# Gated multi-branch attention layer with memory heads, output projection and layer normalisation

A Trainium2 kernel in raw Bass, and a series of changes to it. Each change is traced through the code, then its result is given.

Weights come in slabs of 8 pieces, each of two 128-row tiles, and the sync engine loads the pieces into the four slots of `raw`. For each piece the scalar engine copies `raw` to a float32r high half, in `split` (`hi`) for all but the last four pieces, the vector engine subtracts to get the low half (`lo`), and the tensor engine sums three products into the two banks `acc`. The stationary operands are split in the same way by `stat_part`, from the memory into `b_hl` and from the input into `x_hl`. Attention, gating and normalisation steps run as jobs between the pieces of later slabs. Semaphores order everything: `w_landed`, `hi_ready`, `lo_ready` and `piece_used` carry the weight ring, and `stat_hi` and `stat_lo` carry the stationary operands.

## The inputs

The reference program's inputs, by name, type and shape:

~~~text
x: float32 [1, 256, 2048]
mem: float32 [1, 256, 2048]
positions: int32 [1, 256]
w_in: float32 [2048, 7186]
cmp_pos_k: float32 [32, 128]
w_cmp1_k: float32 [32, 128, 128]
w_cmp2_k: float32 [128, 128]
cmp_pos_v: float32 [32, 128]
w_cmp1_v: float32 [32, 128, 128]
w_cmp2_v: float32 [128, 128]
w_mem_kv: float32 [2048, 1024]
w_out: float32 [2048, 2048]
ln_gain: float32 [2048]
ln_bias: float32 [2048]
~~~

## The kernel

This version passes the check below. Parts that the changes do not touch are left out, as marked.

~~~python
from contextlib import ExitStack
import concourse.bass as bass
from concourse import mybir
from concourse.alu_op_type import AluOpType as ALU
F32 = mybir.dt.float32
F32R = mybir.dt.float32r
I32 = mybir.dt.int32
ACT = mybir.ActivationFunctionType
AX_X = mybir.AxisListType.X
P = 128
S = 256
T = S // P
D = 2048
KT = D // P
COLS = 512
HEADS = 6
GROUP = 3
BRANCHES = 3
MEM_HEADS = 4
N_CMP = (S - 32) // 16 + 1
CMP_LEN = 32
CMP_STRIDE = 16
CMP_PAD = 16
GATES = HEADS * BRANCHES
PIECE_KT = 2
PIECES = KT // PIECE_KT
RING = 4
SCALE = float(P) ** -0.5
ALPHA = 2.0 ** 0.25
EPS = 1e-5
# ... lines 31 to 33 left out
SLABS = OUT0 + D // COLS
C_MASK = 0
C_CMASK = C_MASK + 3 * P
C_NONE = C_CMASK + 16 * T
C_ID = C_NONE + T
C_INV = C_ID + P
C_SUMG = C_INV + P // 2
C_SUM4 = C_SUMG + GATES
C_ALL = C_SUM4 + 32
TWO_PI = (201 / 2 ** 5, 253 / 2 ** 17, 170 / 2 ** 25, 3.968374e-09)
PI_BELOW = 3.1415925
ROUND = 12582912.0
G_MEMK, G_QMEM, G_CMP, G_SEL, G_WIN, G_HEAD = 0, 2, 4, 6, 7, 8
G_Z = G_HEAD + 2 * HEADS
U_HEAD = MEM_HEADS
UNITS = U_HEAD + 4 * HEADS
class Count:
    def __init__(self, engine, semaphore):
        self.engine, self.semaphore, self.base, self.n = engine, semaphore, 0, 0
    def mark(self, instruction):
        instruction.then_inc(self.semaphore, 1)
        self.n += 1
    def wait(self):
        self.engine.wait_ge(self.semaphore, self.base + self.n)
    def loop(self, turn, per_turn):
        self.entry, self.per_turn = self.base + self.n, per_turn
        self.base, self.n = self.entry + turn * per_turn, 0
    def end_loop(self, turns):
        assert self.n == self.per_turn, self.n
        self.base, self.n = self.entry + turns * self.per_turn, 0
def build(nc, w, x_t, mem_t, x, w_gate, positions, consts, cmp_pos, w1_k, w1_v, w2, gain, bias, out):
    with ExitStack() as ctx:
        def sb(name, shape, dt=F32):
            return ctx.enter_context(nc.sbuf_tensor(name, shape, dt))
        def bank(name):
            return ctx.enter_context(nc.psum_tensor(name, [P, 512], F32))
        def sem(name):
            return ctx.enter_context(nc.semaphore(name))
# ... lines 72 to 121 left out
        wg_raw = sb("wg_raw", [P, KT, GATES])
        wg_hl = sb("wg_hl", [P, KT, 2, GATES], F32R)
        logits_t = probs[0:2 * GATES, 1, 0:S]
        gates = sb("gates", [P, T, GATES])
        waiter = sb("waiter", [P, 1])
        top = sb("top", [P, 2, T])
        shift = sb("shift", [P, 2, T])
        total = sb("total", [P, 2, T])
        weight = sb("weight", [P, 2, T])
        stats = sb("stats", [P, T, 4, 6])
        moments = sb("moments", [P, T, 2])
        rstd = sb("rstd", [P, T])
        power = sb("power", [P, T])
        start_up = sb("start_up", [P, 1])
        spread = sb("spread", [P, T])
        centre = sb("centre", [P, T])
        acc = [bank(f"acc{t}") for t in range(T)]
        score = [bank(f"score{e}") for e in range(2)]
        xpose = [bank(f"xpose{e}") for e in range(2)]
        mixed = [bank(f"mixed{e}") for e in range(2)]
        w_landed = [sem(f"w_landed{i}") for i in range(RING)]
        first_tile_landed = sem("first_tile_landed")
        first_tile_hi = sem("first_tile_hi")
        first_tile_lo = sem("first_tile_lo")
        mem_landed = [sem(f"mem_landed{i}") for i in range(PIECES)]
        x_landed = [sem(f"x_landed{i}") for i in range(4)]
        con_landed = sem("con_landed")
        w1_landed = sem("w1_landed")
        res_landed = sem("res_landed")
        affine_landed = sem("affine_landed")
        out_landed = sem("out_landed")
        hi_ready = sem("hi_ready")
        lo_ready = sem("lo_ready")
        piece_used = sem("piece_used")
        first_done = sem("first_done")
        last_done = sem("last_done")
        acc_free = sem("acc_free")
        y_free = sem("y_free")
        stat_hi = sem("stat_hi")
        stat_lo = sem("stat_lo")
        wg_hi = sem("wg_hi")
        wg_lo = sem("wg_lo")
        logits_done = sem("logits_done")
        logits_taken = sem("logits_taken")
        gates_done = sem("gates_done")
# ... lines 167 to 193 left out
        gt_hi = sem("gt_hi")
        gt_lo = sem("gt_lo")
        moments_ready = sem("moments_ready")
        rstd_ready = sem("rstd_ready")
        centre_ready = sem("centre_ready")
        pow_ready = sem("pow_ready")
        scaled = sem("scaled")
        rows_ready = sem("rows_ready")
        gain_done = sem("gain_done")
        last_rows_ready = sem("last_rows_ready")
        dve_step = sem("dve_step")
        act_step = sem("act_step")
        block = ctx.enter_context(nc.Block())
        @block.sync
        def _(sp):
            def slab(s, first=False, before=None, after=None):
                for j in range(PIECES):
                    if before:
                        before(j)
                    if not (first and j < RING):
                        sp.wait_ge(lo_ready, PIECES * s + j - RING + 1)
                    if first and j == 0:
                        sp.dma_start(raw[:, 0, 0], w[0, :, 0, :]).then_inc(first_tile_landed, 16)
                        sp.dma_start(raw[:, 0, 1:], w[0, :, 1:PIECE_KT, :]).then_inc(w_landed[0], 16)
                        continue
                    sp.dma_start(raw[:, j % RING], w[s, :, j * PIECE_KT:(j + 1) * PIECE_KT, :]
                                 ).then_inc(w_landed[j % RING], 16)
                    if after:
                        after(j)
            def mem_part(j):
                ks = slice(PIECE_KT * j, PIECE_KT * (j + 1))
                sp.dma_start(mem_raw[:, ks, :], mem_t[:, ks, :]).then_inc(mem_landed[j], 16)
            def x_part(j):
                if j < 4:
                    ks = slice(4 * j, 4 * (j + 1))
                    sp.dma_start(x_raw[:, ks, :], x_t[:, ks, :]).then_inc(x_landed[j], 16)
            def w1_part(w1, source):
                def part(j):
                    ls = slice(CMP_LEN // PIECES * j, CMP_LEN // PIECES * (j + 1))
                    sp.dma_start(w1[:, ls, :], source[:, ls, :]).then_inc(w1_landed, 16)
                return part
            slab(MEM_K, first=True, before=mem_part)
            sp.dma_start(con[:], consts[:, :]).then_inc(con_landed, 16)
            sp.dma_start(pos_i[:], positions[:, :]).then_inc(con_landed, 16)
            sp.dma_start(cpos[:], cmp_pos[:, :, :]).then_inc(con_landed, 16)
            sp.dma_start(w2_sb[:], w2[:, :, :]).then_inc(con_landed, 16)
            sp.dma_start(wg_raw[:], w_gate[:, :, :]).then_inc(con_landed, 16)
            slab(MEM_V, after=x_part)
            slab(Q_MEM)
            sp.wait_ge(stat_lo, PIECES + 4)
            slab(KV_CMP, after=w1_part(w1k, w1_k))
            slab(KV_SEL, after=w1_part(w1v, w1_v))
            with nc.Fori(KV_WIN, SLABS, engines=(sp.engine,)) as s:
                slab(s)
            for t in range(T):
                for c in (0, 1, 3, 2):
                    sp.wait_ge(*((last_rows_ready, t + 1) if c == 3 else (rows_ready, 3 * t + c + 1)))
                    sp.dma_start(out[t * P:(t + 1) * P, c * COLS:(c + 1) * COLS],
                                 res[:, t, c * COLS:(c + 1) * COLS]).then_inc(out_landed, 16)
            sp.wait_ge(out_landed, 16 * 4 * T)
        @block.gpsimd
        def _(pool):
            nc.gpsimd.memset(power[:], -0.5).then_inc(pow_ready, 1)
            nc.gpsimd.memset(area_c[:], 0.0).then_inc(zeroed, 1)
            pool.wait_ge(pow_ready, 1)
            for t in range(T):
                pool.wait_ge(moments_ready, t + 1)
                nc.gpsimd.tensor_tensor(rstd[:, t:t + 1], spread[:, t:t + 1], power[:, t:t + 1], ALU.pow)\
                    .then_inc(rstd_ready, 1)
                part = res[:, t, 3 * COLS:]
                pool.wait_ge(scaled, t + 1)
                nc.gpsimd.tensor_tensor(part, part, gain_sb[:, 3 * COLS:], ALU.mult).then_inc(gain_done, 1)
                pool.wait_ge(gain_done, t + 1)
                nc.gpsimd.tensor_tensor(part, part, bias_sb[:, 3 * COLS:], ALU.add).then_inc(last_rows_ready, 1)
        @block.tensor
        def _(pe):
            def slab(s, stationary, jobs=None, before=None, first=False, accs_by_vector=None):
                jobs = jobs or {}
                for j in range(PIECES):
                    if before:
                        before(j)
                    if not (first and j == 0):
                        pe.wait_ge(lo_ready, PIECES * s + j + 1)
                    for t in range(T):
                        if j == 0 and not first:
                            if accs_by_vector is None:
                                pe.wait_ge(acc_free, T * (s - 1) + t + 1)
                            else:
                                pe.wait_ge(y_free, T * accs_by_vector + t + 1)
                        for k in range(j * PIECE_KT, (j + 1) * PIECE_KT):
                            if first and j == 0 and t == 0:
                                pe.wait_ge(*((first_tile_lo, 1) if k == 0 else (lo_ready, 1)))
                            for a, b in ((0, 0), (0, 1), (1, 0)):
                                mm = nc.tensor.matmul(
                                    acc[t][:], stationary[:, a, k, t * P:(t + 1) * P],
                                    split[:, j % RING, b, k % PIECE_KT, :],
                                    start=(k == 0 and a + b == 0), stop=(k == KT - 1 and a == 1))
                        if t == T - 1:
                            mm.then_inc(piece_used, 1)
                        elif j == PIECES - 1:
                            mm.then_inc(first_done, 1)
                        if j + t / 2 in jobs:
                            jobs[j + t / 2]()
            def xposes(group, sources, wait=None):
                if wait:
                    pe.wait_ge(*wait)
                for i, source in enumerate(sources):
                    tr = nc.tensor.transpose(xpose[group % 2][:, i * P:(i + 1) * P], source, ident)
                tr.then_inc(xpose_done, 1)
            def scores(n, e, q_t, k_t, kind, free=True):
                if free:
                    pe.wait_ge(pt_ready, n - 1)
                o = score[e]
                if kind == "causal":
                    parts = ((0, o[:, 0:P], k_t[:, 0:P]), (1, o[:, P:3 * P], k_t))
                elif kind == "full":
                    parts = ((0, o[:, 0:S], k_t), (1, o[:, S:2 * S], k_t))
                else:
                    parts = ((0, o[:, 0:N_CMP], k_t), (1, o[:, 16:16 + N_CMP], k_t))
                for t, dst, k in parts:
                    mm = nc.tensor.matmul(dst, q_t[:, t * P:(t + 1) * P], k, start=True, stop=True)
                mm.then_inc(scores_done, 1)
            def probs_transpose(n, e, kind):
                pe.wait_ge(probs_ready, n + 1)
                if kind == "cmp":
                    for t in range(T):
                        tr = nc.tensor.transpose(score[e][0:N_CMP, t * P:(t + 1) * P],
                                                 probs[:, e, 16 * t:16 * t + N_CMP], ident)
                else:
                    for to, i in enumerate((0, 1, 2) if kind == "causal" else (0, 2, 1, 3)):
                        tr = nc.tensor.transpose(score[e][:, to * P:(to + 1) * P],
                                                 probs[:, e, i * P:(i + 1) * P], ident)
                tr.then_inc(pt_done, 1)
            def mix(n, e, into, v, kind, start=True, stop=True):
                pe.wait_ge(pt_ready, n + 1)
                o = mixed[into]
                if kind == "cmp":
                    mm = nc.tensor.matmul(o[:, 0:S], v, probs_t[0:N_CMP, e, 0:S], start=start, stop=stop,
                                          skip_group_check=True)
                else:
                    late = P if kind == "causal" else 0
                    nc.tensor.matmul(o[:, 0:S], v(0), probs_t[:, e, 0:S], start=start, stop=False,
                                     skip_group_check=True)
                    mm = nc.tensor.matmul(o[:, late:S], v(1), probs_t[:, e, S:2 * S - late], start=False, stop=stop,
                                          skip_group_check=True)
                mm.then_inc(pv_done, 1)
            def four(group, free):
                pe.wait_ge(con_landed, 16 * 5)
                pe.wait_ge(acc_free, T * (four_slab[group] + 1))
                for b in range(2):
                    xposes(group + b, [nat[:, t, (2 * b + i) * P:(2 * b + i + 1) * P]
                                       for i in range(2) for t in range(T)],
                           (xpose_out, group + b - 1) if free else None)
            four_slab = {G_MEMK: MEM_K, G_QMEM: Q_MEM, G_CMP: KV_CMP}
            slab(MEM_K, b_hl, before=lambda j: pe.wait_ge(stat_lo, j + 1), first=True)
            slab(MEM_V, b_hl, {1.5: lambda: four(G_MEMK, False)})
            def x_quarter(j):
                if j % 2 == 0:
                    pe.wait_ge(stat_lo, PIECES + j // 2 + 1)
            slab(Q_MEM, x_hl, before=x_quarter)
            def gate_logits():
                pe.wait_ge(wg_lo, 1)
                for k in range(KT):
                    for a in range(2):
                        mm = nc.tensor.matmul(mixed[0][0:2 * GATES, 0:S], wg_hl[:, k].rearrange("p b g -> p (b g)"),
                                              x_hl[:, a, k, :], start=(k + a == 0), stop=(k == KT - 1 and a == 1))
                mm.then_inc(logits_done, 1)
            def gate_sum():
                pe.wait_ge(logits_taken, 1)
                for t in range(T):
                    mm = nc.tensor.matmul(mixed[1][:, t * GATES:(t + 1) * GATES], logits_t[:, t * P:(t + 1) * P],
                                          con[0:2 * GATES, C_SUMG:C_SUMG + GATES], start=True, stop=True)
                mm.then_inc(gates_done, 1)
            slab(KV_CMP, x_hl, {1.5: lambda: four(G_QMEM, True), 3.5: gate_logits, 5.5: gate_sum})
            def mem_scores(n):
                pe.wait_ge(xpose_out, G_QMEM + 2)
                scores(n, n % 2, mem_q_t[:, n], mem_k_t[:, n], "full", free=n > 1)
            def mem_mix(n):
                pe.wait_ge(gates_tanh, 1)
                if n > 1:
                    pe.wait_ge(out_taken, n - 1)
                mix(n, n % 2, n % 2, lambda k: mem_v[:, k, n, :], "full")
            mem_transpose = lambda n: probs_transpose(n, n % 2, "full")
            slab(KV_SEL, x_hl, {
# ... lines 378 to 381 left out
                6: lambda: mem_mix(2), 6.5: lambda: mem_mix(3)})
            def branch_keys(group, count):
                pe.wait_ge(roped, count)
                xposes(group, [rot[:, t, i, :] for i in range(2) for t in range(T)], (xpose_out, group - 1))
            slab(KV_WIN, x_hl, {2.5: lambda: branch_keys(G_SEL, 1)})
            def compress_hidden():
                pe.wait_ge(w1_landed, 16 * 2 * PIECES)
                pe.wait_ge(blocks_ready, 1)
                pe.wait_ge(out_taken, MEM_HEADS)
# ... lines 391 to 397 left out
            def compress_sum():
                pe.wait_ge(partial_taken, 1)
                for which in range(2):
                    mm = nc.tensor.matmul(mixed[which][:, 0:2 * CMP_PAD], partial[:, which],
                                          con[:, C_SUM4:C_SUM4 + 32], start=True, stop=True)
                mm.then_inc(hid_done, 1)
            def compress_out():
                pe.wait_ge(hid_ready, 1)
                nc.tensor.matmul(mixed[0][:, 0:2 * CMP_PAD], w2_sb[:, 0, :], hid[:, 0, :], start=True, stop=True)
                for g in range(2):
                    mm = nc.tensor.matmul(mixed[1][0:N_CMP, g * P:(g + 1) * P],
                                          hid[:, 1, g * CMP_PAD:g * CMP_PAD + N_CMP], w2_sb[:, 1, :],
                                          start=True, stop=True)
                mm.then_inc(cmp_done, 1)
# ... lines 412 to 417 left out
                    def head_xposes():
                        pe.wait_ge(roped, 3 + h)
                        sources = (nat[:, 0, 0:P], nat[:, 1, 0:P], rot[:, 0, 0, :], rot[:, 1, 0, :],
                                   rot[:, 0, 1, :], rot[:, 1, 1, :], rot[:, 0, 2, :], rot[:, 1, 2, :])
                        for b in range(2):
                            pe.wait_ge(xpose_out, group + b - 1)
                            for i in range(4):
                                tr = nc.tensor.transpose(xpose[b][:, i * P:(i + 1) * P], sources[4 * b + i], ident)
                            tr.then_inc(xpose_done, 1)
                    def nsa_scores(e):
                        pe.wait_ge(xpose_out, group + 2)
                        scores(unit + e, e, head_t[:, 1], nsa_k_t[:, e, g], "causal")
                    def nsa_mix(e):
                        if e == 0:
                            pe.wait_ge(cmp_ready, 1)
                            pe.wait_ge(out_taken, MEM_HEADS + 2 * h)
                        mix(unit + e, e, 0, lambda k: nsa_v[:, e, k, g], "causal", start=(e == 0), stop=False)
                    def moba_scores():
                        scores(unit + 2, 0, head_t[:, 2], head_t[:, 3], "causal")
                    def cmp_scores():
                        scores(unit + 3, 1, head_t[:, 0], cmp_k_t[:, g, 0:N_CMP], "cmp")
                    def moba_mix():
                        mix(unit + 2, 0, 1, lambda k: nat[:, k, 3 * P:4 * P], "causal")
                    def cmp_mix():
                        mix(unit + 3, 1, 0, cmp_v[:, g], "cmp", start=False)
# ... lines 443 to 465 left out
            def gated_quarter(j):
                if j % 2 == 0:
                    pe.wait_ge(gt_lo, 2 * (j // 2) + 2)
# ... lines 469 to 471 left out
            for t in range(T):
                pe.wait_ge(y_free, T * (SLABS - 2 - OUT0) + t + 1)
                for j in range(PIECES):
                    if t == 0:
                        pe.wait_ge(lo_ready, PIECES * (SLABS - 1) + j + 1)
                    for k in range(j * PIECE_KT, (j + 1) * PIECE_KT):
                        for a, b in ((0, 0), (0, 1), (1, 0)):
                            mm = nc.tensor.matmul(acc[t][:], b_hl[:, a, k, t * P:(t + 1) * P],
                                                  last_slot(j)[:, b, k % PIECE_KT, :],
                                                  start=(k == 0 and a + b == 0), stop=(k == KT - 1 and a == 1))
                mm.then_inc(last_done, 1)
        @block.scalar
        def _(act):
            def hi(s, j, first=False):
                act.wait_ge(w_landed[j % RING], 16 * (PIECES // RING * s + j // RING + 1))
                if not (first and j < RING):
                    act.wait_ge(piece_used, PIECES * s + j - RING + 1)
                nc.scalar.activation(split[:, j % RING, 0], raw[:, j % RING], ACT.Copy).then_inc(hi_ready, 1)
            def slab(s, jobs=None, first=False):
                for j in range(PIECES):
                    hi(s, j, first)
                    if jobs and j in jobs:
                        jobs[j]()
            def take(s, place):
                act.wait_ge(first_done, s + 1)
                nc.scalar.activation(place(0), acc[0][:], ACT.Copy).then_inc(acc_free, 1)
                act.wait_ge(piece_used, PIECES * (s + 1))
                nc.scalar.activation(place(1), acc[1][:], ACT.Copy).then_inc(acc_free, 1)
            def xpose_take(group, place):
                act.wait_ge(xpose_done, group + 1)
                nc.scalar.activation(place, xpose[group % 2][:], ACT.Copy).then_inc(xpose_out, 1)
            def four(group, place):
                for b in range(2):
                    xpose_take(group + b, place[:, 2 * b:2 * b + 2].rearrange("p a t -> p (a t)"))
            def exps(n, e, kind):
                act.wait_ge(max_ready, n + 1)
                src = score[e] if kind == "full" else probs[:, e]
                spans = {"causal": ((0, P), (P, 3 * P)), "full": ((0, S), (S, 2 * S)),
                         "cmp": ((0, N_CMP), (16, 16 + N_CMP))}[kind]
                for t, (lo, up) in enumerate(spans):
                    ex = nc.scalar.activation(probs[:, e, lo:up], src[:, lo:up], ACT.Exp, scale=SCALE,
                                              bias=shift[:, e, t:t + 1], accum_out=total[:, e, t:t + 1])
                ex.then_inc(exp_ready, 1)
            def pt_take(n, e, kind, free=True):
                act.wait_ge(pt_done, n + 1)
                if free:
                    act.wait_ge(pv_done, n - 1)
                rows, width = {"causal": (P, 3 * P), "full": (P, 4 * P), "cmp": (N_CMP, S)}[kind]
                nc.scalar.activation(probs_t[0:rows, e, 0:width], score[e][0:rows, 0:width], ACT.Copy
                                     ).then_inc(pt_ready, 1)
            def stat_part(raw_t, dst, c, width=4):
                ks = slice(width * c, width * (c + 1))
                nc.scalar.activation(dst[:, 0, ks, :], raw_t[:, ks, :], ACT.Copy).then_inc(stat_hi, 1)
            act.wait_ge(pow_ready, 1)
            nc.scalar.activation(start_up[:], power[:, 0:1], ACT.Copy)
            for j in range(PIECES):
                act.wait_ge(mem_landed[j], 16)
                stat_part(mem_raw, b_hl, j, PIECE_KT)
                if j == 0:
                    act.wait_ge(first_tile_landed, 16)
                    nc.scalar.activation(split[:, 0, 0, 0], raw[:, 0, 0], ACT.Copy).then_inc(first_tile_hi, 1)
                    act.wait_ge(w_landed[0], 16)
                    nc.scalar.activation(split[:, 0, 0, 1:], raw[:, 0, 1:], ACT.Copy).then_inc(hi_ready, 1)
                else:
                    hi(MEM_K, j, first=True)
            def x_quarter(c):
                act.wait_ge(x_landed[c], 16)
                stat_part(x_raw, x_hl, c)
            slab(MEM_V, {1: lambda: take(MEM_K, lambda t: nat[:, t, :]), 3: lambda: x_quarter(0),
                         4: lambda: (four(G_MEMK, mem_k_t), x_quarter(1)),
                         5: lambda: x_quarter(2), 6: lambda: x_quarter(3)})
            def sine_tables():
                act.wait_ge(reduced, 2)
                nc.scalar.activation(sn[:], angle, ACT.Sin)
                nc.scalar.activation(cs[:], turns, ACT.Sin).then_inc(sines, 1)
            slab(Q_MEM, {1: lambda: take(MEM_V, lambda t: mem_v[:, t].rearrange("p h d -> p (h d)")),
                         7: sine_tables})
            def gate_split():
                act.wait_ge(con_landed, 16 * 5)
                nc.scalar.activation(wg_hl[:, :, 0], wg_raw[:], ACT.Copy).then_inc(wg_hi, 1)
            def logits_take():
                act.wait_ge(logits_done, 1)
                nc.scalar.activation(logits_t, mixed[0][0:2 * GATES, 0:S], ACT.Copy).then_inc(logits_taken, 1)
            def gate_take():
                act.wait_ge(gates_done, 1)
                nc.scalar.activation(gates[:].rearrange("p t g -> p (t g)"), mixed[1][:, 0:T * GATES], ACT.Tanh,
                                     scale=0.5).then_inc(gates_tanh, 1)
            slab(KV_CMP, {1: lambda: take(Q_MEM, lambda t: nat[:, t, :]), 2: gate_split,
                          4: lambda: four(G_QMEM, mem_q_t), 5: logits_take, 7: gate_take})
            def take_kv_cmp():
                take(KV_CMP, lambda t: nat[:, t, :])
            def units(fn, ns_kinds):
                for e, (n, kind) in enumerate(ns_kinds):
                    fn(n, e, kind)
            def unit(fn, n, **kw):
                fn(n, n % 2, "full", **kw)
# ... lines 568 to 571 left out
            def take_branch(s, which):
                for t in range(T):
                    act.wait_ge(first_done, s + 1) if t == 0 else act.wait_ge(piece_used, PIECES * (s + 1))
                    nc.scalar.activation(nat[:, t, 0:2 * P], acc[t][:, 0:2 * P], ACT.Copy)
                    nc.scalar.activation(nsa_v[:, which, t].rearrange("p g d -> p (g d)"), acc[t][:, 2 * P:4 * P],
                                         ACT.Copy).then_inc(acc_free, 1)
            def branch_keys(group, which):
                xpose_take(group, nsa_k_t[:, which].rearrange("p g t -> p (g t)"))
            slab(KV_WIN, {1: lambda: take_branch(KV_SEL, 0), 5: lambda: branch_keys(G_SEL, 0)})
            def partial_take():
                act.wait_ge(partial_done, 1)
                for which in range(2):
                    cp = nc.scalar.activation(partial[:, which], mixed[which][:, 0:P], ACT.Copy)
                cp.then_inc(partial_taken, 1)
            def hid_tanhs():
                act.wait_ge(hid_done, 1)
                for which in range(2):
                    nc.scalar.activation(hid_tanh[:, which], mixed[which][:, 0:2 * CMP_PAD], ACT.Tanh, scale=0.5)
                    th = nc.scalar.activation(hid_in[:, which], mixed[which][:, 0:2 * CMP_PAD], ACT.Copy)
                th.then_inc(hid_taken, 1)
            def cmp_take():
                act.wait_ge(cmp_done, 1)
                nc.scalar.activation(cmp_k_t[:].rearrange("p g n -> p (g n)"), mixed[0][:, 0:2 * CMP_PAD], ACT.Copy)
                nc.scalar.activation(cmp_v[:].rearrange("n g d -> n (g d)"), mixed[1][0:N_CMP, 0:2 * P],
                                     ACT.Copy).then_inc(cmp_ready, 1)
            def load_res():
                act.wait_ge(hid_done, 1)
                act.dma_start(res, x[:, :, :]).then_inc(res_landed, 16)
            slab(HEAD0, {1: lambda: take_branch(KV_WIN, 1), 3: partial_take, 4: hid_tanhs,
                         5: lambda: branch_keys(G_WIN, 1), 7: lambda: (cmp_take(), load_res())})
            with nc.Fori(HEAD0 + 1, HEAD0 + 1 + HEADS, engines=(act.engine,)) as s:
# ... lines 603 to 606 left out
                def take_head():
                    act.wait_ge(pv_done, unit)
                    take(s - 1, lambda t: nat[:, t, :])
                def take_head_xposes():
                    for b in range(2):
                        act.wait_ge(xpose_done, group + b + 1)
                        nc.scalar.activation(head_t[:, 2 * b:2 * b + 2].rearrange("p a t -> p (a t)"),
                                             xpose[b][:], ACT.Copy).then_inc(xpose_out, 1)
                slab(s, {1: take_head, 4: lambda: (take_head_xposes(), units(exps, nsa)),
                         5: lambda: units(pt_take, nsa), 6: lambda: units(exps, rest),
                         7: lambda: units(pt_take, rest)})
            def take_z(s, i, first=False):
                if not first:
                    act.wait_ge(gt_lo, 2 * i)
                take(s, lambda t: nat[:, t, :])
                act.wait_ge(acc_free, T * (s + 1))
                nc.scalar.activation(tanh_z, nat[:], ACT.Tanh, scale=0.5).then_inc(tanh_ready, 1)
            def gated_hi(i):
                for b in range(2):
                    act.wait_ge(gated_ready, 2 * i + b + 1)
                    nc.scalar.activation(b_hl[:, 0, bass.ds(4 * i + 2 * b, 2), :], gated[:, 2 * b:2 * b + 2, :],
                                         ACT.Copy).then_inc(gt_hi, 1)
            act.wait_ge(pv_done, UNITS)
            slab(Z0 + 1, {1: lambda: take_z(Z0, 0, first=True), 6: lambda: gated_hi(0)})
            with nc.Fori(Z0 + 2, OUT0, engines=(act.engine,)) as s:
                slab(s, {1: lambda: take_z(s - 1, s - (Z0 + 1)), 6: lambda: gated_hi(s - (Z0 + 1))})
            slab(OUT0, {1: lambda: take_z(OUT0 - 1, 3), 6: lambda: gated_hi(3)})
            def load_affine():
                act.wait_ge(gated_ready, 8)
                act.dma_start(gain_sb, gain.to_broadcast([P, D])).then_inc(affine_landed, 16)
                act.dma_start(bias_sb, bias.to_broadcast([P, D])).then_inc(affine_landed, 16)
# ... lines 638 to 640 left out
            last = SLABS - 1
            for j in range(PIECES):
                if j < RING:
                    hi(last, j)
                else:
                    act.wait_ge(w_landed[j % RING], 16 * (PIECES // RING * last + 2))
                    nc.scalar.activation(last_slot(j)[:, 0], raw[:, j % RING], ACT.Copy).then_inc(hi_ready, 1)
            for t in range(T):
                act.wait_ge(centre_ready, t + 1)
                part = res[:, t, 3 * COLS:]
                nc.scalar.activation(part, part, ACT.Identity, scale=rstd[:, t:t + 1],
                                     bias=centre[:, t:t + 1]).then_inc(scaled, 1)
        @block.vector
        def _(dve):
            own = Count(dve, dve_step)
            def lo(s, j):
                dve.wait_ge(hi_ready, PIECES * s + j + 1)
                nc.vector.tensor_tensor(split[:, j % RING, 1], raw[:, j % RING],
                                        split[:, j % RING, 0].bitcast(F32), ALU.subtract).then_inc(lo_ready, 1)
            def slab(s, jobs=None):
                for j in range(PIECES):
                    lo(s, j)
                    if jobs and j in jobs:
                        jobs[j]()
            def stat_part(raw_t, dst, c, n, width=4):
                ks = slice(width * c, width * (c + 1))
                dve.wait_ge(stat_hi, n + 1)
                nc.vector.tensor_tensor(dst[:, 1, ks, :], raw_t[:, ks, :], dst[:, 0, ks, :].bitcast(F32),
                                        ALU.subtract).then_inc(stat_lo, 1)
            for j in range(PIECES):
                stat_part(mem_raw, b_hl, j, j, PIECE_KT)
                if j == 0:
                    for ready, count, ks in ((first_tile_hi, first_tile_lo, slice(0, 1)),
                                             (hi_ready, lo_ready, slice(1, PIECE_KT))):
                        dve.wait_ge(ready, 1)
                        nc.vector.tensor_tensor(split[:, 0, 1, ks], raw[:, 0, ks], split[:, 0, 0, ks].bitcast(F32),
                                                ALU.subtract).then_inc(count, 1)
                else:
                    lo(MEM_K, j)
            x_quarter = lambda c: stat_part(x_raw, x_hl, c, PIECES + c)
            slab(MEM_V, {3: lambda: x_quarter(0), 4: lambda: x_quarter(1), 5: lambda: x_quarter(2),
                         6: lambda: x_quarter(3)})
            half = P // 2
            def make_angles():
                dve.wait_ge(con_landed, 16 * 5)
                own.mark(nc.vector.tensor_copy(pos_f[:], pos_i[:]))
                own.wait()
                for t in range(T):
                    for i in range(2):
                        ins = nc.vector.tensor_scalar(cs[:, t, i * half:(i + 1) * half], con[:, C_INV:C_INV + half],
                                                      pos_f[:, t:t + 1], None, ALU.mult)
                own.mark(ins)
            def reduce_angles(i):
                value, quarter = ((angle, 0.0), (turns, 0.25))[i]
                own.wait()
                own.mark(nc.vector.tensor_scalar(sn[:], cs[:], 0.15915494309189535, quarter, ALU.mult, ALU.add))
                own.wait()
                own.mark(nc.vector.tensor_scalar(sn[:], sn[:], ROUND, None, ALU.add))
                own.wait()
                own.mark(nc.vector.tensor_scalar(sn[:], sn[:], ROUND, None, ALU.subtract))
                own.wait()
                source = cs[:]
# ... lines 703 to 706 left out
                if i:
                    own.mark(nc.vector.tensor_scalar(value, value, 1.5707963267948966, None, ALU.add))
                else:
                    for t in range(T):
                        ins = nc.vector.tensor_scalar(value[:, t, 0:half], value[:, t, 0:half], -1.0, None, ALU.mult)
# ... lines 712 to 715 left out
            def gate_split():
                dve.wait_ge(wg_hi, 1)
                nc.vector.tensor_tensor(wg_hl[:, :, 1], wg_raw[:], wg_hl[:, :, 0].bitcast(F32), ALU.subtract)\
                    .then_inc(wg_lo, 1)
            def gate_finish():
                dve.wait_ge(gates_tanh, 1)
                nc.vector.tensor_scalar(gates[:], gates[:], 0.5, 0.5, ALU.mult, ALU.add).then_inc(gates_ready, 1)
            slab(KV_CMP, {2: gate_split, 7: gate_finish})
            def maxima(n, e, kind, free=True):
                dve.wait_ge(scores_done, n + 1)
                if free:
                    dve.wait_ge(pt_done, n - 1)
                nc.vector.memset(waiter[:], 0.0)
                if kind == "full":
                    for t in range(T):
                        ins = nc.vector.tensor_reduce(top[:, e, t:t + 1], score[e][:, t * S:(t + 1) * S], AX_X, ALU.max)
                else:
                    spans = ((0, P, C_MASK), (P, 3 * P, C_MASK + P)) if kind == "causal" else \
                        ((0, N_CMP, C_CMASK), (16, 16 + N_CMP, C_CMASK + 16))
                    for t, (a, b, m) in enumerate(spans):
# ... lines 736 to 750 left out
            def normalise(n, e, kind):
                spans = {"causal": ((0, P), (P, 3 * P)), "full": ((0, S), (S, 2 * S)),
                         "cmp": ((0, N_CMP), (16, 16 + N_CMP))}[kind]
                for t, (a, b) in enumerate(spans):
                    ins = nc.vector.tensor_scalar(probs[:, e, a:b], probs[:, e, a:b], weight[:, e, t:t + 1], None,
                                                  ALU.mult)
                ins.then_inc(probs_ready, 1)
            def out_take(n, into, place):
                dve.wait_ge(pv_done, n + 1)
                nc.vector.tensor_copy(place, mixed[into][:, 0:S]).then_inc(out_taken, 1)
            def mem_pair(q):
                for e in range(2):
                    maxima(2 * q + e, e, "full", free=q > 0)
                for e in range(2):
                    weights(2 * q + e, e)
                    normalise(2 * q + e, e, "full")
            def mem_out(q):
                for e in range(2):
                    out_take(2 * q + e, e, mem_q_t[:, 2 * q + e])
            slab(KV_SEL, {3: lambda: mem_pair(0), 6: lambda: (mem_out(0), mem_pair(1)), 7: lambda: mem_out(1)})
            def rope(s, count, turned_groups):
                half = P // 2
                dve.wait_ge(acc_free, T * (s + 1))
# ... lines 774 to 795 left out
            def rope_selected():
                dve.wait_ge(sines, 1)
                rope(KV_SEL, 2, G_SEL)
            slab(KV_WIN, {2: rope_selected, 5: make_blocks})
            def hidden_silu():
                dve.wait_ge(hid_taken, 1)
                own.mark(nc.vector.tensor_scalar(hid_tanh[:], hid_tanh[:], 0.5, 0.5, ALU.mult, ALU.add))
                own.wait()
                nc.vector.tensor_tensor(hid[:], hid_tanh[:], hid_in[:], ALU.mult).then_inc(hid_ready, 1)
# ... lines 805 to 810 left out
                def nsa_pair():
                    for e in range(2):
                        maxima(unit + e, e, "causal")
                    dve.wait_ge(gates_ready, 1)
                    for e in range(2):
                        weights(unit + e, e, gate(1 + e))
                        normalise(unit + e, e, "causal")
                def rest_pair():
                    maxima(unit + 2, 0, "causal")
                    maxima(unit + 3, 1, "cmp")
                    weights(unit + 2, 0)
                    normalise(unit + 2, 0, "causal")
                    weights(unit + 3, 1, gate(0), "cmp")
                    normalise(unit + 3, 1, "cmp")
                def heads_out():
                    out_take(unit + 2, 1, heads[:, bass.ds(h, 1), :].rearrange("p o t -> p (o t)"))
                    out_take(unit + 3, 0, heads[:, bass.ds(h + HEADS, 1), :].rearrange("p o t -> p (o t)"))
                slab(s, {1: lambda: rope(s - 1, 3, G_HEAD + 2 * h), 4: nsa_pair, 6: rest_pair, 7: heads_out})
                own.end_loop(HEADS)
            def make_silu(i):
                dve.wait_ge(tanh_ready, i + 1)
                nc.vector.scalar_tensor_tensor(silu, tanh_z, 1.0, nat[:], ALU.add, ALU.mult).then_inc(silu_ready, 1)
            def gate_heads(i, source):
# ... lines 834 to 838 left out
                for b in range(2):
                    dve.wait_ge(gt_hi, 2 * i + b + 1)
                    part = lambda hl: b_hl[:, hl, bass.ds(4 * i + 2 * b, 2), :]
                    nc.vector.tensor_tensor(part(1), gated[:, 2 * b:2 * b + 2, :], part(0).bitcast(F32),
                                            ALU.subtract).then_inc(gt_lo, 1)
            z_jobs = lambda i, source: {3: lambda: make_silu(i), 6: lambda: gate_heads(i, source)}
            slab(Z0 + 1, z_jobs(0, lambda b: heads[:, 2 * b:2 * b + 2, :]))
# ... lines 846 to 849 left out
            def statistics(o, t):
                return nc.vector.bn_stats(stats[:, t, bass.ds(o, 1), :].rearrange("p o k -> p (o k)"),
                                          res[:, t, bass.ds(o * COLS, COLS)])
            def take_y(o, t):
                cols = bass.ds(o * COLS, COLS)
                dve.wait_ge(*((piece_used, PIECES * (OUT0 + 1) + PIECES * o) if t else (first_done, OUT0 + 1 + o)))
                nc.vector.scalar_tensor_tensor(res[:, t, cols], res[:, t, cols], ALPHA, acc[t][:],
                                               ALU.mult, ALU.add).then_inc(y_free, 1)
            def slab_statistics(o):
                dve.wait_ge(y_free, T * o + 2)
                for t in range(T):
                    statistics(o, t)
# ... lines 862 to 866 left out
            for j in range(PIECES):
                if j < RING:
                    lo(last, j)
                else:
                    dve.wait_ge(hi_ready, PIECES * last + j + 1)
                    nc.vector.tensor_tensor(last_slot(j)[:, 1], raw[:, j % RING], last_slot(j)[:, 0].bitcast(F32),
                                            ALU.subtract).then_inc(lo_ready, 1)
                if j in (1, 2):
                    take_y(2, j - 1)
# ... lines 876 to 903 left out
def _constants():
# ... lines 905 to 916 left out
    c[:2 * GATES, C_SUMG:C_SUMG + GATES] = np.tile(np.eye(GATES, dtype=np.float32), (2, 1))
    c[:, C_SUM4:C_SUM4 + 32] = np.tile(np.eye(32, dtype=np.float32), (4, 1))
# ... lines 919 to 921 left out
def kernel(**inputs):
# ... lines 923 to 955 left out
    args = [nc.dram_tensor(k, v.shape, mybir.dt.from_np(v.dtype), kind="ExternalInput").ap() for k, v in arrays.items()]
    out = nc.dram_tensor("out", (S, D), F32, kind="ExternalOutput").ap()
# ... lines 958 to 961 left out
~~~

## The check

Each version is built for the chip and then run in the instruction-level simulator with its race detector on. The run must end, and the outputs must be finite and agree with the reference within bounds. A version can fail by a data race (a PSUM bank conflict among them), a semaphore race, a deadlock, NaN or inf, wrong values, a read of memory that it has not written, or a refusal by the build. The simulator fills memory that was never written with NaN and refuses most reads of bytes that still belong to an earlier tile.

## Change 1, to the kernel above

~~~diff
--- before.py
+++ after.py
@@ -281,8 +281,6 @@
                             else:
                                 pe.wait_ge(y_free, T * accs_by_vector + t + 1)
                         for k in range(j * PIECE_KT, (j + 1) * PIECE_KT):
-                            if first and j == 0 and t == 0:
-                                pe.wait_ge(*((first_tile_lo, 1) if k == 0 else (lo_ready, 1)))
                             for a, b in ((0, 0), (0, 1), (1, 0)):
                                 mm = nc.tensor.matmul(
                                     acc[t][:], stationary[:, a, k, t * P:(t + 1) * P],
~~~

The change removes from the tensor engine's `slab` the waits on `first_tile_lo` and `lo_ready` inside the first slab's first piece, and keeps the guard `if not (first and j == 0)`. Two things are to be checked: whether the remaining wait on `stat_lo` orders those matmuls after the writes of `split[:, 0]`, and whether `first_tile_lo` may be incremented with no engine waiting on it.

In the first slab `before` is `lambda j: pe.wait_ge(stat_lo, j + 1)`, so piece 0 starts at `stat_lo` 1. The vector engine gives that count in `stat_part` at j = 0, after waiting only for `stat_hi` at 1, which the scalar engine's copy into `b_hl` increments. The copy into `split[:, 0, 0, 0]` comes after that one on the scalar engine, behind `act.wait_ge(first_tile_landed, 16)`. The guard `if not (first and j == 0)` skips `lo_ready` here.

The first matmul, k = 0 with (a, b) = (0, 0), reads exactly that tile of `split`. The chain `stat_hi`, `stat_lo`, matmul ends one scalar instruction short of the write, so the read and the write are unordered. Tile 1 and the low half `split[:, 0, 1]` are equally uncovered, but the loop reaches them later.

`first_tile_lo` gets one increment, from the vector subtract that writes `split[:, 0, 1, 0:1]`. An increment blocks nobody, so a count left at 1 is harmless. The data race on `split` remains.

Verdict: it fails with a data race.

Result: the version failed with a data race.

~~~text
RaceCondition: Single-core race (core 0)
READ(split) without proper synchronization with prior op WRITE(split) which is Activation instruction #3, but this READ is only synchronized with Activation instructions through #2.
Prior Instruction I-2316 : ACT Activation wait:S[first_tile_landed]>=16 out=[dt.float32r@split_set:[[8192, 128], [1, 512]]] in=[dt.float32@raw_set:[[4096, 128], [1, 512]], 0, 1, 0] func=ActivationFunctionType.Copy  update:S[first_tile_hi]++1
Current Instruction I-271 :  PE Matmult wait:S[stat_lo]>=1 out=[dt.float32@acc0_set:[[512, 128], [1, 512]]] in=[dt.float32r@split_set:[[8192, 128], [1, 512]], dt.float32r@b_hl_set:[[8192, 128], [1, 128]]] start_tensor_calc=True stop_tensor_calc=False tile_size=(128, 128) tile_position=(0, 0) 
~~~

## Change 2, to the kernel above

~~~diff
--- before.py
+++ after.py
@@ -272,8 +272,7 @@
                 for j in range(PIECES):
                     if before:
                         before(j)
-                    if not (first and j == 0):
-                        pe.wait_ge(lo_ready, PIECES * s + j + 1)
+                    pe.wait_ge(lo_ready, PIECES * s + j + 1)
                     for t in range(T):
                         if j == 0 and not first:
                             if accs_by_vector is None:
@@ -281,8 +280,6 @@
                             else:
                                 pe.wait_ge(y_free, T * accs_by_vector + t + 1)
                         for k in range(j * PIECE_KT, (j + 1) * PIECE_KT):
-                            if first and j == 0 and t == 0:
-                                pe.wait_ge(*((first_tile_lo, 1) if k == 0 else (lo_ready, 1)))
                             for a, b in ((0, 0), (0, 1), (1, 0)):
                                 mm = nc.tensor.matmul(
                                     acc[t][:], stationary[:, a, k, t * P:(t + 1) * P],
~~~

The tensor engine's `slab` now waits on `lo_ready` before every piece, the first included, and no longer waits on `first_tile_lo`. Two things are to be checked: whether `lo_ready` at 1 implies that the vector engine's earlier write of `split[:, 0, 1, 0:1]`, which increments `first_tile_lo`, has finished, and whether `lo_ready` can reach 1 before any matmul has run.

Two vector subtracts prepare piece 0. The first waits for `first_tile_hi`, writes `split[:, 0, 1, 0:1]` and increments `first_tile_lo`; the second waits for `hi_ready`, writes tile 1 and brings `lo_ready` to 1. The Trainium skill's page "PSUM — Partial Sum Buffer" states that VectorE's queue is strict FIFO and that an update attached to an engine instruction fires on its completion. The second subtract runs through the same pipeline behind the first, so `lo_ready` at 1 follows both. The scalar copies of both tiles are covered as well, because they carry the increments the subtracts waited for.

`slab(MEM_K, first=True, before=mem_part)` loads `w[0, ...]`, so s is 0 and the new wait asks for 8 * 0 + 0 + 1 = 1. The sync engine skips its `lo_ready` wait for j < 4. The scalar engine waits for `pow_ready`, `mem_landed[0]`, `first_tile_landed` and `w_landed[0]`, the vector engine for scalar increments. None needs a matmul: `piece_used` is first awaited at j = 4, for 1, which piece 0 supplies.

Verdict: it passes the check.

Result: the version passed the check.

## Change 3, on top of change 2

~~~diff
--- before.py
+++ after.py
@@ -140,9 +140,6 @@
         xpose = [bank(f"xpose{e}") for e in range(2)]
         mixed = [bank(f"mixed{e}") for e in range(2)]
         w_landed = [sem(f"w_landed{i}") for i in range(RING)]
-        first_tile_landed = sem("first_tile_landed")
-        first_tile_hi = sem("first_tile_hi")
-        first_tile_lo = sem("first_tile_lo")
         mem_landed = [sem(f"mem_landed{i}") for i in range(PIECES)]
         x_landed = [sem(f"x_landed{i}") for i in range(4)]
         con_landed = sem("con_landed")
@@ -212,10 +209,6 @@
                         before(j)
                     if not (first and j < RING):
                         sp.wait_ge(lo_ready, PIECES * s + j - RING + 1)
-                    if first and j == 0:
-                        sp.dma_start(raw[:, 0, 0], w[0, :, 0, :]).then_inc(first_tile_landed, 16)
-                        sp.dma_start(raw[:, 0, 1:], w[0, :, 1:PIECE_KT, :]).then_inc(w_landed[0], 16)
-                        continue
                     sp.dma_start(raw[:, j % RING], w[s, :, j * PIECE_KT:(j + 1) * PIECE_KT, :]
                                  ).then_inc(w_landed[j % RING], 16)
                     if after:
@@ -524,13 +517,7 @@
             for j in range(PIECES):
                 act.wait_ge(mem_landed[j], 16)
                 stat_part(mem_raw, b_hl, j, PIECE_KT)
-                if j == 0:
-                    act.wait_ge(first_tile_landed, 16)
-                    nc.scalar.activation(split[:, 0, 0, 0], raw[:, 0, 0], ACT.Copy).then_inc(first_tile_hi, 1)
-                    act.wait_ge(w_landed[0], 16)
-                    nc.scalar.activation(split[:, 0, 0, 1:], raw[:, 0, 1:], ACT.Copy).then_inc(hi_ready, 1)
-                else:
-                    hi(MEM_K, j, first=True)
+                hi(MEM_K, j, first=True)
             def x_quarter(c):
                 act.wait_ge(x_landed[c], 16)
                 stat_part(x_raw, x_hl, c)
@@ -666,14 +653,7 @@
                                         ALU.subtract).then_inc(stat_lo, 1)
             for j in range(PIECES):
                 stat_part(mem_raw, b_hl, j, j, PIECE_KT)
-                if j == 0:
-                    for ready, count, ks in ((first_tile_hi, first_tile_lo, slice(0, 1)),
-                                             (hi_ready, lo_ready, slice(1, PIECE_KT))):
-                        dve.wait_ge(ready, 1)
-                        nc.vector.tensor_tensor(split[:, 0, 1, ks], raw[:, 0, ks], split[:, 0, 0, ks].bitcast(F32),
-                                                ALU.subtract).then_inc(count, 1)
-                else:
-                    lo(MEM_K, j)
+                lo(MEM_K, j)
             x_quarter = lambda c: stat_part(x_raw, x_hl, c, PIECES + c)
             slab(MEM_V, {3: lambda: x_quarter(0), 4: lambda: x_quarter(1), 5: lambda: x_quarter(2),
                          6: lambda: x_quarter(3)})
~~~

The change drops the three `first_tile_*` semaphores and treats the first piece like the others, with one load, one `hi` and one `lo`. Two things are to be checked: whether `w_landed[0]`, `hi_ready` and `lo_ready` still advance by the amounts that later waits count on, and whether the waits in `hi`, `lo` and the tensor engine's `slab` cover both tiles of piece 0.

The single load of `raw[:, 0]` adds 16 to `w_landed[0]`, the amount that the load of `raw[:, 0, 1:]` added in the version it starts from. `hi(MEM_K, 0, first=True)` waits for 16 * (2 * 0 + 0 + 1) = 16, skips `piece_used` because j < 4, and adds 1 to `hi_ready`. `lo(MEM_K, 0)` waits for that 1 and adds 1 to `lo_ready`. The removed branches added the same 1 and 1, so every later threshold meets the same totals. The removed `continue` skipped the whole-piece load, which now runs, and `after`, which is None in this slab.

Piece 0 is k = 0 and 1. The load takes `w[s, :, 0:2, :]`, and the full 16 says all of it has landed. `hi` then writes both tiles of `split[:, 0, 0]`, and `lo` writes both tiles of `split[:, 0, 1]`. The tensor engine waits for `lo_ready` at 1, which follows `lo` and, through `hi_ready`, `hi`. The reload of slot 0 at j = 4 also waits for `lo_ready` at 1, when both readers of `raw[:, 0]` have finished.

Verdict: it passes the check.

Result: the version passed the check.
